# A change to a kernel

A Trainium2 kernel in raw Bass. Each change is traced through the code before it is run; then its result is given, and at the end why.

## The inputs

From the reference program:

~~~python
D_MODEL = 1024
BATCH = 1
SEQ = 512
DEPTH = 2
N_EVEN = (DEPTH + 1) // 2
N_ODD = DEPTH // 2
EPS = 1e-6
ROPE_THETA = 10000.0
BLOCK = 128
A_HEADS = 8
A_KV_HEADS = 2
A_GROUP = A_HEADS // A_KV_HEADS
A_HEAD_DIM = D_MODEL // 16
A_WINDOW = 128
A_WIDTH = A_HEADS * A_HEAD_DIM
A_KV_WIDTH = A_KV_HEADS * A_HEAD_DIM
B_WIDTH = D_MODEL // 2
POOL_WINDOWS = (2, 4, 8, 16)
B_GROUPS = len(POOL_WINDOWS)
B_GROUP_DIM = B_WIDTH // B_GROUPS
EVEN_IN = A_WIDTH + 2 * A_KV_WIDTH + B_WIDTH
C_HEADS = 8
C_NOPE = 64
C_ROPE = 32
C_VDIM = 64
C_Q_RANK = D_MODEL // 4
C_KV_RANK = D_MODEL // 8
C_WIDTH = C_HEADS * C_VDIM
D_WIDTH = D_MODEL // 2
D_BLOCKS = 8
D_BLOCK_DIM = D_WIDTH // D_BLOCKS
CONV_WIDTH = 4
LRU_C = 8.0
ODD_IN = C_Q_RANK + C_KV_RANK + C_ROPE + 2 * D_WIDTH
D_FF = 4 * D_MODEL
F32 = jnp.float32
DEPTH_2 = 1
PLE_DIM = 256
D_MIX = D_MODEL
HEAD_DIM = 64
RMS_EPS = 1e-6
CONV_W = D_MIX // 4
CONV_K = 3
NSA_HEADS = 6
NSA_KV_HEADS = 2
NSA_GROUP = NSA_HEADS // NSA_KV_HEADS
def setup_inputs(seed=0):
    out = dict(first_inputs(seed))
    for name, value in second_inputs(seed + 1).items():
        if name != "x":
            out[name + "_2"] = value
    return out
def setup_inputs(seed=0):
    import zlib
    import numpy as np
    out = dict(_drawn_inputs(seed))
    spreads = {}
    factors = {'e_norm_mix': 4.451,
     'e_sink': 8.0,
     'e_pool_scale': 4.474,
     'o_norm_mix': 3.407,
     'o_g_cq': 8.0,
     'o_g_ckv': 8.0,
     'o_conv_b': 10.306,
     'o_lru_ba': 64.0,
     'o_lru_bx': 64.0,
     'final_norm': 7.958,
     'conv_b_2': 28.294,
     'norm_mlp': 6.632,
     'norm_mix_2': 5.162,
     'cmp_pe_2': 23.27,
     'p_2': 8.0,
     'w_ple_gate_2': 8.0,
     'w_ple_proj_2': 8.0}
    for name, (base, spread) in spreads.items():
        noise = np.random.default_rng([zlib.crc32(name.encode()), seed]).standard_normal(out[name].shape)
        drawn = base * np.exp(spread * noise) if base else spread * noise
        out[name] = __import__('jax').numpy.asarray(drawn.astype(out[name].dtype))
    for name, factor in factors.items():
        out[name] = (out[name] * factor).astype(out[name].dtype)
    return out
~~~

## The kernel

This version passes the check below. Parts that the changes do not touch are left out, as marked.

~~~python
from contextlib import ExitStack
import concourse.bass as bass
import numpy as np
from concourse import mybir
F32 = mybir.dt.float32
F32R = mybir.dt.float32r
ALU = mybir.AluOpType
ACT = mybir.ActivationFunctionType
AX = mybir.AxisListType.X
P = 128
SEQ = 512
D = 1024
KT = D // P
TT = SEQ // P
FF = 4 * D
SUBS = 8
# ... lines 17 to 20 left out
LRU_C = 8.0
# ... lines 22 to 31 left out
BESIDE_EVEN = ("ein", "pool", "eout_a")
# ... lines 33 to 36 left out
                    ("qr", 1, 1, 0), ("qn", 2, 1, 2), ("kn", 2, 1, 4), ("qn", 3, 2, 0), ("kn", 3, 2, 2)]}
MLA_BLOCKS = {"mq": 1, "mv": 3}
RANKS = {"qr": 2, "qn": 2, "kn": 1, "v": 1}
MLA_FIRST = 4
BESIDE_MLA = ("lru", 0), ("lru", 1), ("mattn", 0)
BEHIND_MLA = ("lru", 2), ("lru", 3), ("mattn", 1), ("mattn", 2), ("mattn", 3)
LRU_UNITS = [0, 4, 1, 5, 2, 6, 3, 7]
Z_HOSTS = [27, 21, 24, 11, 12, 28, 22, 25, 29, 23, 26, 13, 17, 14, 15, 16, 8, 9, 18, 19, 20, 30, 31, 32,
           10, 6, 7, 2, 4, 3, 5, 0, 1]
assert sorted(Z_HOSTS) == list(range(33))
Z_ASIDES = {4: ((1, "turn27"),), 7: ((4, "turn28"),), 10: ((4, "turn29"),), 11: ((4, "hid0"),), 14: ((4, "hid1"),),
            15: ((4, "turn14"),), 16: ((1, "gates"), (5, "cmp")), 17: ((4, "turn16"),),
# ... lines 49 to 54 stand in the diff
            for at, aside in Z_ASIDES.get(n, ()):
                if at == k:
                    yield "aside", n, aside
            yield "product", n, k
        if n in Z_PARTS:
            yield "part", n, Z_PARTS[n]
def z_order():
    out = []
    for kind, n, what in z_work():
        if kind == "aside":
            out.append(what)
        elif kind == "product" and what == KT - 1:
            out.append(Z_HOSTS[n])
        elif kind == "part" and what[1] == 3:
            out.append(f"part{what[0]}")
# ... lines 70 to 76 left out
STAGES = [("ein", 10, 8), ("pool", 4, 1), ("eout_a", 8, len(OUT_EARLY)), ("eout", 8, len(OUT_LATE)), ("up0", 32, 8), ("down0", 8, 32),
# ... lines 78 to 90 left out
LATE = {"eout": OUT_LATE, "oout_b": BEHIND_MLA}
LATE_BANKS = (2, 3, 0, 1)
def block_ends():
    out, used = [], 0
    for name, tiles, k in STAGES:
        ends, s, t = {}, SUB0[name], TILE0[name]
        if name == "zin":
            for i, host in enumerate(Z_HOSTS):
                out.append(("tile", t + Z_ORDER.index(host) + 1))
                if i in Z_PARTS:
                    kv, part = Z_PARTS[i]
                    if part == 3:
                        out.append(("tile", t + Z_ORDER.index(f"part{kv}") + 1))
# ... lines 104 to 120 left out
        for b in range(SUB0[name] // SUBS, -(-end // SUBS)):
            last = min(SUBS * (b + 1), end) - 1
            if last in ends:
                out.append(("tile", ends[last]))
# ... lines 125 to 130 left out
SPLITS = [("even", 8), ("pool", (0, 1)), ("eattn", (0,)), ("pool", (2, 3)), ("eattn", (1,)), ("eattn", (2, 3)),
          ("mlp0", 8), ("odd", 8), ("cq", 2),
# ... lines 133 to 139 left out
NORMS = [("even", 8), ("mlp0", 8), ("odd", 8), ("cq", 2), ("ckv", 1), ("mlp1", 8), ("final", 16),
# ... lines 141 to 146 left out
PARAM_COLS = [("g_even", 8), ("g_mlp0", 8), ("g_odd", 8), ("g_mlp1", 8), ("g_final", 8), ("g_mix2", 8),
              ("g_out", 8), ("g_cq", 2), ("g_ckv", 1), ("pool_scale", 4), ("conv_w", 16), ("conv_b", 4),
              ("gate_b", 16), ("lam", 8), ("conv2_w", 6), ("conv2_b", 2), ("pe", 64), ("sink", 8), ("pool_edge", 64),
# ... lines 150 to 171 left out
UNIT0 = {"even": 0, "mla": len(EVEN), "last": len(EVEN) + len(MLA)}
# ... lines 173 to 183 left out
    for step in range(n_steps):
        events = []
        for stage, i, k in work[at:at + e_pace(step)]:
# ... lines 187 to 201 left out
def o_steps(n_steps):
    work, done, blocks, at, ends = o_work(), [], [], 0, 0
    for step in range(n_steps):
        events = []
        for stage, i, k in work[at:at + o_pace(step)]:
            if stage == "mv":
                kind, n, block, sub = MLA_TILES["mv"][i]
                last = k == RANKS[kind] - 1
                ends += last and (i + 1 == NTILES["mv"] or MLA_TILES["mv"][i + 1][2] > block)
            else:
                last = k == len(BESIDE_MLA) - 1
                ends += (i * len(BESIDE_MLA) + k) % SUBS == SUBS - 1
            if last:
# ... lines 215 to 225 left out
def z_steps(n_steps):
    work = [w for w in z_work(HEAD)] + [("out2", i, k) for i, k in OUT2_HEAD]
    done, blocks, at, ends = [], [], 0, HEAD
    for step in range(n_steps):
        names, left = [], pace(step)
        while at < len(work) and left:
# ... lines 232 to 237 left out
            if kind == "product" and what == KT - 1:
                names.append(Z_HOSTS[n])
                ends += 1
            if kind == "part":
                ends += 1
                if what[1] == 3:
                    names.append(f"part{what[0]}")
# ... lines 245 to 248 left out
def program(nc, x_t, stream, params, consts, ropes, p_t, out_t):
    with ExitStack() as ctx:
# ... lines 251 to 256 left out
        opA = nc.alloc_sbuf_tensor_at("opA", [P, 2, KT, SEQ], F32R, offset=base)
        op_any = nc.alloc_sbuf_tensor_at("op_any", [P, 49, SEQ], F32R, offset=base)
        opC = nc.alloc_sbuf_tensor_at("opC", [P, 2, KT, SEQ], F32R, offset=base + 33 * SEQ * 4)
        x = sb("x", [P, KT, SEQ])
# ... lines 261 to 274 left out
        small = sb("small", [P, 16, 8])
# ... lines 276 to 285 left out
        acc_full, z_ready = sem("acc_full"), sem("z_ready")
# ... lines 287 to 289 left out
        x_in = [sem(f"x_in{m}") for m in range(KT)]
        par_in, con_in, rope_in, p_in = (sem(s) for s in ("par_in", "con_in", "rope_in", "p_in"))
# ... lines 292 to 301 left out
        lam_act, sp_made = sem("lam_act"), sem("sp_made")
# ... lines 303 to 312 left out
        def g(name, i=0, n=1):
            return par[:, PCOL[name][0] + i:PCOL[name][0] + i + n]
        ident = c("ident")
        def square_sum(name, m=0):
            return rms[:, 1 if name == "cq" or name == "final" and m % 2 == 0 else 2, :]
        def z(i, layer):
            return arena[:, i + 16 * (layer % 2), :]
        def Z(layer):
            return lambda i: z(i, layer)
        z0, z1, z2 = Z(0), Z(1), Z(2)
        splits = {}
        def place(name, op, first, n):
            for i in range(n):
                splits[name, i] = (op[:, 0, first + i, :], op[:, 1, first + i, :])
        for name, op, first, n in (
                ("even", opC, 0, 8),
                ("mlp0", opA, 0, 8), ("odd", opA, 0, 8), ("mlp1", opC, 0, 8), ("mix2", opC, 0, 8),
                ("conv2", opC, 0, 2), ("nsa2", opC, 4, 1), ("ple", opA, 0, 8)):
            place(name, op, first, n)
# ... lines 332 to 353 left out
        RMS_ORDER = NORM | {"mix2": NORM["final"], "final": NORM["mix2"]}
# ... lines 355 to 371 left out
        def z_banks():
            t0, held, out = TILE0["zin"], {}, {}
            for n in range(HEAD):
                out[Z_HOSTS[n]] = (4 + (t0 + n) % 4, None)
                held[4 + (t0 + n) % 4] = z_tile(Z_HOSTS[n])
# ... lines 377 to 387 left out
        def down_bank(layer, m):
            return bank[4 + (TILE0[f"down{layer}"] + m) % 4 if m < 4 else m - 4]
# ... lines 390 to 393 left out
        def unit(u, family):
            if family == "even":
# ... lines 396 to 411 left out
            if "r" in u:
# ... lines 413 to 415 left out
                return dict(qk=[(z2(8 + u["r"])[b, P * qt:P * (qt + 1)],
# ... lines 417 to 421 left out
                            out=(b.start, P * qt), gate=gates[:, col:col + 1], first=br == 0, last=br == 2)
# ... lines 423 to 429 left out
        FAMILY = {"even": [unit(u, "even") | {"group": u["group"]} for u in EVEN],
                  "mla": [unit(u, "mla") | {"group": u["group"]} for u in MLA],
                  "last": [unit(u, "last") | {"group": u["group"]} for u in LAST]}
        GROUP0 = {"even": 0, "mla": 4}
        def out_bank(family, group):
            return LAST_BANK[group] if family == "last" else (GROUP0[family] + group) % 2
# ... lines 436 to 446 left out
        def _(sp):
            for what, n in (("x", 0), ("w", 0), ("x", 1), ("w", 1), ("w", 2), ("x", 2), ("x", 3), ("w", 3)):
                if what == "x":
                    sp.dma_start(x[:, n, :], x_t[P * n:P * (n + 1), :]).then_inc(x_in[n], 16)
# ... lines 451 to 456 left out
            for m in range(KT):
                sp.wait_ge(y_ready, m + 1)
                sp.dma_start(out_t[P * m:P * (m + 1), :], arena[:, m, :]).then_inc(stored, 16)
            sp.wait_ge(stored, 16 * KT)
# ... lines 461 to 468 left out
        def _(pe):
# ... lines 470 to 475 left out
            def product(out, slot, k, hi, lo, first, last):
                wh, wl = w_hi[:, slot, P * k:P * (k + 1)], w_lo[:, slot, P * k:P * (k + 1)]
                pe.matmul(out, wh, hi, start=first, stop=False)
                pe.matmul(out, wh, lo, start=False, stop=False)
                return pe.matmul(out, wl, hi, start=False, stop=last)
            def head(stage, op, norm, after_down=False):
                t0, b0 = TILE0[stage], SUB0[stage] // SUBS
                for k in range(KT):
                    need_split(op, k)
                    for i in range(HEAD):
                        if k == 0:
                            if t0 + i >= 4:
                                pe.wait_ge(z_ready, t0 + i - (7 if after_down else 3))
                            pe.wait_ge(lo_made, b0 + i + 1)
# ... lines 490 to 500 stand in the diff
                count = subs or (lambda i: nsub)
                end = s + sum(count(i) for i in range(ntiles))
                s += SUBS * headed
                for i in range(headed, ntiles):
                    t = t0 + i
                    pe.wait_ge(z_ready, t - 3)
                    for k in range(count(i)):
                        if s % SUBS == 0:
                            pe.wait_ge(lo_made, s // SUBS + 1)
                        hi, lo = operand(i, k)
                        mm = product(bank[4 + t % 4][:, 0:n], s // SUBS % RING, s % SUBS, hi, lo, k == 0, k == count(i) - 1)
# ... lines 512 to 522 left out
            def norm_sums(name):
                pe.wait_ge(sq_used, SQ0[name] + NORM_TILES[name])
                kinds = 2 if name == "final" else 1
                for col in range(TT * kinds):
                    t = col % TT
                    mm = pe.matmul(bank[2 if name == "ckv" else 0][:, col:col + 1],
                                   square_sum(name, col // TT)[:, P * t:P * (t + 1)], c("ones"),
                                   start=col == 0, stop=col == TT * kinds - 1, skip_group_check=True)
                mm.then_inc(sums_full, 1)
            def norm_spread(name):
                pe.wait_ge(rtok_ready, NORM[name] + 1)
                if name == "final":
                    pe.wait_ge(rms_ready, RMS_ORDER[name])
                for t in range(TT):
                    mm = pe.matmul(bank[3 if name == "ckv" else 1][:, P * t:P * (t + 1)], rtok[:, NORM[name], t:t + 1].broadcast_to([P, P]), ident,
                                   start=True, stop=True)
                mm.then_inc(rms_full, 1)
            turn_count = [0]
            def rotate(n, tile, ready, rot, m, b):
                pe.wait_ge(z_ready, ready)
# ... lines 543 to 545 left out
            def turn_values(tiles):
                for tile, ready in tiles:
                    pe.wait_ge(z_ready, ready)
# ... lines 549 to 554 left out
            def attention(family, beside=lambda step: None, fill=lambda step: None):
                units, u0 = FAMILY[family], UNIT0[family]
                pairs = len(units) // 2
                def scores(p):
# ... lines 559 to 561 left out
                    for part in range(parts):
                        for i in (2 * p, 2 * p + 1):
                            u = units[i]
                            mm = pe.matmul(bank[2 + i % 2][:, 0:u["n"]], *u["qk"][part], start=part == 0, stop=part == parts - 1)
                            if part == parts - 1:
                                mm.then_inc(s_full, 1)
                def values(p):
# ... lines 569 to 571 left out
                    if family == "last" and i in (0, 8, 16, DILATED):
                        pe.wait_ge(z_ready, z_tile("turn16" if i == DILATED else f"turn{27 + i // 8}") + 1)
                    if family == "last" and group and units[i - 1]["group"] != group:
                        pe.wait_ge(o_out, (0, 1, 2, 2, 3, 4)[group])
                    elif family != "last" and group >= 2 and units[i - 1]["group"] != group:
                        pe.wait_ge(split_lo, SPLIT_AT["eattn" if family == "even" else "mattn", group - 2] + 1)
                    count = len(units[i]["v"])
                    for b in range(count):
                        for half in range(2):
# ... lines 581 to 583 left out
                            mm = pe.matmul(into[at:at + 64, col:col + P], u["v"][b], tmp[0:kw, 4 + half, P * b:P * (b + 1)],
                                           start=(b == 0 and u.get("first", True)),
                                           stop=(b == count - 1 and u.get("last", True)), skip_group_check=True)
# ... lines 587 to 604 left out
                        values(step - VALUE_LAG)
                    if 0 <= step - TURN_LAG < pairs:
                        turns(step - TURN_LAG)
                    fill(step)
            def mlp(layer):
                op, arena0 = f"mlp{layer}", 16 * ((layer + 1) % 2)
                t0, b0 = TILE0[f"up{layer}"], SUB0[f"up{layer}"] // SUBS
                def up(i, j):
                    t = RING * i + (t0 + j)
                    pe.wait_ge(z_ready, t - 3)
                    pe.wait_ge(lo_made, RING * i + (b0 + j + 1))
                    for k in range(KT):
# ... lines 617 to 623 stand in the diff
                    for j in range(RING):
                        up(i, j)
                b1 = b0 + FF // P
                t1 = t0 + FF // P
                def down(i, j, first, last):
                    pe.wait_ge(lo_made, RING * i + (b1 + j + 1))
                    pe.wait_ge(mlp_lo, RING * i + (layer * FF // P + j + 1))
                    for m in (4, 5, 6, 7, 0, 1, 2, 3) if first else range(KT):
                        if first and m == 0:
                            pe.wait_ge(z_ready, t1)
                        mm = product(down_bank(layer, m)[:, :], (b1 + j) % RING, m, mlp_op[:, 0, j % 2, :], mlp_op[:, 1, j % 2, :], first, last)
                        if last:
                            mm.then_inc(acc_full, 1)
                    if not last:
                        mm.then_inc(block_used, 1)
                for j in range(RING):
                    down(0, j, j == 0, False)
                with pe.Fori(1, FF // P // RING - 1) as i:
                    for j in range(RING):
                        down(i, j, False, False)
# ... lines 644 to 650 stand in the diff
            def e_product(stage, i, k):
                t, count = TILE0[stage] + i, {a: n for a, _, n in STAGES}[stage]
                s = SUB0[stage] + i * count + k
                if k == 0 and t >= 4:
                    pe.wait_ge(z_ready, t - 1)
                if s % SUBS == 0 or k == 0:
                    pe.wait_ge(lo_made, s // SUBS + 1)
                what = ("even", k) if stage == "ein" else ("pool", i) if stage == "pool" else OUT_EARLY[k]
                if what[0] == "pooled":
                    pe.wait_ge(z_ready, TILE0["pool"] + what[1] + 1)
                else:
# ... lines 662 to 667 left out
            for k in range(E_AHEAD):
                if k in (2, 5):
                    rotate_even(k // 3)
                e_product("ein", HEAD, k)
# ... lines 672 to 680 left out
            def beside_even(step):
                if step == 1:
                    turn_values([(z0(5), TILE0["ein"] + EIN.index(5) + 1)])
# ... lines 684 to 689 left out
            attention("even", beside_even, fill_even)
            def late(stage, family):
                t0, s0, n = TILE0[stage], SUB0[stage], len(LATE[stage])
                for at, (i, k) in enumerate(late_order(n)):
                    s = s0 + at
                    if k == 0 and i < 4:
                        pe.wait_ge(z_ready, t0 + i - (1 if i < 2 else 3))
                    if k == 0 and i == 4:
                        pe.wait_ge(masked, UNIT0[family] + len(FAMILY[family]))
                    if s % SUBS == 0:
                        pe.wait_ge(lo_made, s // SUBS + 1)
                    need_split(*LATE[stage][k])
                    into = bank[4 + (t0 + i) % 4 if i < 4 else LATE_BANKS[i - 4]][:, :]
                    mm = product(into, s // SUBS % RING, s % SUBS, *splits[LATE[stage][k]], k == 0, k == n - 1)
                    if k == n - 1:
                        mm.then_inc(acc_full, 1)
                    elif s % SUBS == SUBS - 1:
                        mm.then_inc(block_used, 1)
# ... lines 708 to 714 stand in the diff
                    norm_sums("ckv")
                if i == 6:
                    norm_spread("cq")
                    norm_spread("ckv")
                    rotate(5, key_rope, TILE0["oin"] + 4, c("rot_mla"), P, 2)
            linear("oin", split_operand("odd"), after=between_oin, headed=HEAD)
            def lru_operand(at):
                def operand(i, k):
                    need_split("xc", at + i // 4)
                    return splits["xc", at + i // 4]
                return operand
            linear("lru_a", lru_operand(0))
            linear("oin_b", split_operand("odd"))
# ... lines 728 to 793 left out
            head("zin", "mix2", "final", after_down=True)
# ... lines 795 to 800 left out
            def fold(kv):
                pe.wait_ge(z_ready, z_tile(f"part{kv}") + 1)
# ... lines 803 to 843 left out
            def part(n, kv, j):
# ... lines 845 to 861 left out
            def out2_part(i, k, first, last):
                b = SUB0["out2"] // SUBS + i
                if first:
# ... lines 865 to 868 left out
                    elif i == 3:
                        pe.wait_ge(masked, UNIT0["last"] + len(LAST))
# ... lines 871 to 873 left out
                mm = product(out2_bank(i)[:, :], b % RING, k, *out2_operand(i, k), first, last)
                if last:
                    mm.then_inc(acc_full, 1)
            def z_fill():
                for kind, n, what in z_work(HEAD):
# ... lines 879 to 881 left out
                    if kind == "part":
                        part(n, *what)
                    else:
# ... lines 885 to 890 left out
                        mm = product(bank[Z_BANK[host][0]][:, :], b % RING, what, *splits["mix2", what], what == 0, what == KT - 1)
                        if what == KT - 1:
# ... lines 893 to 898 left out
            for k in range(KT):
                if k == KT // 2:
                    norm_spread("mix2")
                next(filling)
            def fill_last(step):
                for _ in range(pace(step) - (KT if step == 0 else 0)):
                    next(filling, None)
            def beside_last(step):
                if step == 1:
                    norm_spread("final")
# ... lines 909 to 918 left out
            attention("last", beside_last, fill_last)
            for i in range(HEAD):
                out2_part(i, 4, False, True)
            for i in range(HEAD, KT):
                for k in range(KT):
                    out2_part(i, k, k == 0, k == KT - 1)
# ... lines 925 to 932 left out
            norm_sums("out")
            norm_spread("out")
        @block.scalar
        def _(act):
# ... lines 937 to 959 left out
            def norm(name, gain, ready, next_stage):
                for m in range(KT):
                    ready(m)
                    hi_of(name, m, x[:, m, :], g(gain, m))
                    square(name, m, x[:, m, :])
                prepare(SUB0[next_stage] // SUBS + HEAD)
                if name == "even":
                    act.wait_ge(con_in, 16)
                root(name, D)
# ... lines 969 to 1004 left out
            def mlp(layer):
                t0, b0 = TILE0[f"up{layer}"], SUB0[f"up{layer}"] // SUBS
                arena0 = 16 * ((layer + 1) % 2)
                used0 = BLOCK_END[b0 + FF // P][1] - 1
                def ahead(i, j, base, first=False):
                    b = base + j + RING - 1
                    act.wait_ge(raw_in[b % RING], 16 * i + 16 * (b // RING + 1))
                    if base == b0 or first:
                        act.wait_ge(acc_full, RING * i + (TILE0[f"up{layer}"] + base - b0 + j))
# ... lines 1014 to 1016 left out
                def up(i, j, prepared_ahead=False):
                    if not prepared_ahead:
                        ahead(i, j, b0)
                    t = RING * i + (t0 + j)
                    act.wait_ge(acc_full, t + 1)
                    act.wait_ge(z_ready, t - 1)
                    nc.scalar.activation(tmp[:, j % 2, :], bank[4 + (t0 + j) % 4][:, :], ACT.Relu).then_inc(relu_made, 1)
# ... lines 1024 to 1028 left out
                b1, t1, k0 = b0 + FF // P, t0 + FF // P, layer * FF // P
                src = arena[:, arena0:arena0 + FF // P, :].rearrange("p a b -> p (a b)")
                for k in range(2):
                    act.wait_ge(z_ready, t0 + k + 1)
# ... lines 1033 to 1056 left out
            nc.scalar.activation(small[:, 0, :], g("lam", 0, 8), ACT.Abs).then_inc(lam_act, 1)
            act.wait_ge(lam_act, 1)
            nc.scalar.activation(small[:, 1, :], small[:, 0, :], ACT.Exp, scale=-1.0).then_inc(lam_act, 1)
            def arrived(m):
                if m < RING - 1:
                    prepare(m)
                act.wait_ge(x_in[m], 16)
                if m == 0:
                    for i in range(4, KT):
                        act.dma_start(x[:, i, :], x_t[P * i:P * (i + 1), :]).then_inc(x_in[i], 16)
                if m == 3:
                    act.dma_start(con[:, :], consts).then_inc(con_in, 16)
                    act.dma_start(rope[:, :, :], ropes[0]).then_inc(rope_in, 16)
            norm("even", "g_even", arrived, "ein")
            prepare(HEAD + RING - 1)
            def beside_even(step):
                if step >= 1:
                    for stage, i in E_DONE[step - 1]:
                        if stage == "ein" and EIN[i] in range(6, 10):
# ... lines 1076 to 1086 left out
            def even_out(k):
                group_done("even", k)
                hi_of("eattn", k, bank[(GROUP0["even"] + k) % 2][:, :])
            attention("even", even_out, beside_even, between_even)
# ... lines 1091 to 1095 left out
            norm("mlp0", "g_mlp0", eout_row, "up0")
            mlp(0)
            norm("odd", "g_odd", rows("down0"), "oin")
            b = SUB0["oin"] // SUBS
            half = len(LRU_UNITS) // 2
            def xc_hi(part):
                for i in (2 * part, 2 * part + 1):
                    act.wait_ge(src_ready, 4 + i + 1)
                    if part:
                        act.wait_ge(acc_full, TILE0["oin_b"])
                    hi_of("xc", i, z1(28 + i))
            def gates_of(part):
                t0 = TILE0["lru_b" if part else "lru_a"]
                act.wait_ge(z_ready, t0)
                for i in range(2 * half):
                    act.wait_ge(acc_full, t0 + i + 1)
                    u, kind = LRU_UNITS[half * part + i // 2], i % 2
                    nc.scalar.activation(gate_tile(kind, u), bank[4 + (t0 + i) % 4][:, :], ACT.Sigmoid,
                                         bias=g("gate_b", gate(kind, u))).then_inc(z_ready, 1)
            def decay(pos):
# ... lines 1116 to 1119 left out
                nc.scalar.activation(decay_tmp(u), gate_tile(0, u), ACT.Exp,
                                     scale=small[:, 14, u:u + 1]).then_inc(decay_made, 1)
                nc.scalar.activation(gate_tile(0, u), gate_tile(0, u), ACT.Tanh,
                                     scale=small[:, 15, u:u + 1]).then_inc(decay_made, 1)
            def betas_of(part):
                for i in range(half * part, half * (part + 1)):
# ... lines 1126 to 1128 left out
            act.wait_ge(sp_made, 2)
# ... lines 1130 to 1190 left out
            norm("mlp1", "g_mlp1", oout_row, "up1")
            mlp(1)
            act.wait_ge(src_ready, 13)
            for m in range(KT):
                act.wait_ge(z_ready, TILE0["down1"] + m + 1)
                hi_of("mix2", m, x[:, m, :], small[:, 12, m:m + 1])
                square("final", 2 * m, x[:, m, :])
                square("final", 2 * m + 1, x[:, m, :], g("g_final", m))
            prepare(SUB0["zin"] // SUBS + HEAD)
            root("final", D)
            act.wait_ge(src_ready, 14)
            nc.scalar.activation(std[:, NORM["mix2"], :], small[:, 11, 0:TT], ACT.Sqrt, bias=c("eps"),
# ... lines 1203 to 1259 left out
            attention("last", last_out, beside_last, between_last)
# ... lines 1261 to 1263 left out
            for m in range(KT):
# ... lines 1265 to 1267 left out
            for m in range(KT):
# ... lines 1269 to 1275 left out
        def _(dve):
# ... lines 1277 to 1281 left out
            def step(ins):
                dve.wait_ge(vstep, mark(ins))
            TTn, TS, STT = nc.vector.tensor_tensor, nc.vector.tensor_scalar, nc.vector.scalar_tensor_tensor
            def lo_of(name, i, src, scale=None):
# ... lines 1286 to 1290 left out
                return STT(lo, src, scale, hi.bitcast(F32), ALU.mult, ALU.subtract).then_inc(split_lo, 1)
            def inverse(name, gain=None):
                k = NORM[name]
                dve.wait_ge(std_ready, k + 1)
                if gain is None:
                    nc.vector.reciprocal(rtok[:, k, :], std[:, k, :]).then_inc(rtok_ready, 1)
                else:
                    step(nc.vector.reciprocal(small[:, 9, 0:TT], std[:, k, :]))
                    TTn(rtok[:, k, :], small[:, 9, 0:TT], gain, ALU.mult).then_inc(rtok_ready, 1)
            def rows_of(name, slot=0):
                k = RMS_ORDER[name]
                dve.wait_ge(rms_full, k + 1)
                nc.vector.tensor_copy(rms[:, slot, :], bank[3 if name == "ckv" else 1][:, :]).then_inc(rms_ready, 1)
                dve.wait_ge(rms_ready, k + 1)
            def spread(name, slot=0, gain=None):
                inverse(name, gain)
                rows_of(name, slot)
            def add_square(name, m):
                q = SQ0[name] + m
                dve.wait_ge(sq_ready, q + 1)
                total, new = square_sum(name, m), tmp[:, 4 + q % 2, :]
                if m < (2 if name == "final" else 1):
                    nc.vector.tensor_copy(total, new).then_inc(sq_used, 1)
# ... lines 1314 to 1320 stand in the diff
                        residual_tile(taken_from, step_)
                    m = step_ - ahead
                    if m < 0:
                        continue
                    if ready:
                        ready(m)
                    if name == "final":
                        lo_of("mix2", m, x[:, m, :], gain[:, m:m + 1])
                        add_square(name, 2 * m)
                        add_square(name, 2 * m + 1)
# ... lines 1331 to 1338 stand in the diff
                t = TILE0[name] + i
                dve.wait_ge(acc_full, t + 1)
                if name == "out2":
                    return bank[OUT2_BANKS[i % 4]]
                if name in LATE and i >= 4:
                    return bank[LATE_BANKS[i - 4]]
                if name in BESIDE_EVEN and t >= HEAD or name == "oout_a" or name == "mv" and i >= MLA_FIRST:
                    return bank[6 + t % 2]
                return bank[4 + t % 4]
            def scaled(name, i, out, slot=0, m=P):
                src = taken(name, i)
                TTn(out[0:m, :], src[0:m, :], rms[0:m, slot, :], ALU.mult).then_inc(z_ready, 1)
            def residual_tile(name, m):
# ... lines 1352 to 1354 left out
                TTn(x[:, m, :], src[:, :], x[:, m, :], ALU.add).then_inc(z_ready, 1)
            def rotate(n, tile, m, b, scratch):
# ... lines 1357 to 1362 left out
                TTn(tile[0:m, :], one, two, ALU.add).then_inc(roped, 1)
# ... lines 1364 to 1369 left out
            def attention(family, evacuate, beside=lambda step: None, behind=lambda step: None):
                units, u0 = FAMILY[family], UNIT0[family]
                pairs = len(units) // 2
                def reductions(p):
                    for i in (2 * p, 2 * p + 1):
# ... lines 1375 to 1378 left out
                        if at:
                            col = small[:, 13, u["sink"]:u["sink"] + 1]
# ... lines 1381 to 1383 left out
                        nc.vector.tensor_tensor_reduce(
                            tmp[:, i % 2, at:at + u["n"]], bank[2 + i % 2][:, 0:u["n"]], u["mask"], -u["scale"],
                            3e38 if u["sink"] is None else col, ALU.add, ALU.min, negm[:, i:i + 1]).then_inc(masked, 1)
                def shares(p):
                    inverted = []
                    for i in (2 * p, 2 * p + 1):
                        dve.wait_ge(exp_done, u0 + i + 1)
                        inverted.append(mark(nc.vector.reciprocal(rden[:, i:i + 1], den[:, i:i + 1])))
                    for i in (2 * p, 2 * p + 1):
# ... lines 1393 to 1395 left out
                        if u["gate"] is None:
                            TS(pr, pr, rden[:, i:i + 1], None, ALU.mult).then_inc(p_ready, 1)
                        else:
                            TS(pr, pr, rden[:, i:i + 1], u["gate"], ALU.mult, ALU.mult).then_inc(p_ready, 1)
                for step in range(pairs + VALUE_LAG):
                    beside(step)
                    if step < pairs:
                        reductions(step)
                    if 0 <= step - NORM_LAG < pairs:
                        shares(step - NORM_LAG)
                    if family != "last":
                        behind(step)
                    for k in groups_after(family, step):
                        evacuate(k)
                    if family == "last":
                        behind(step)
# ... lines 1412 to 1417 stand in the diff
                u = arena[:, arena0:arena0 + FF // P, :].rearrange("p a b -> p (a b)")
                step(TTn(rms[:, 1, :], rms[:, 0, :], rms[:, 0, :], ALU.mult))
                v0 = steps[0]
                def up(i, j):
                    dve.wait_ge(relu_made, RING * i + (layer * FF // P + j + 1))
                    TTn(tmp[:, j % 2, :], tmp[:, j % 2, :], rms[:, 1, :], ALU.mult).then_inc(vstep, 1)
                    dve.wait_ge(vstep, RING * i + (v0 + j + 1))
                    TTn(u[:, bass.ds(SEQ * RING * i + SEQ * j, SEQ)], bank[4 + (t0 + j) % 4][:, :], tmp[:, j % 2, :],
                        ALU.mult).then_inc(z_ready, 1)
                def low_part(i, j):
                    dve.wait_ge(mlp_hi, RING * i + (layer * FF // P + j + 1))
                    TTn(mlp_op[:, 1, j % 2, :], u[:, bass.ds(SEQ * RING * i + SEQ * j, SEQ)],
                        mlp_op[:, 0, j % 2, :].bitcast(F32), ALU.subtract).then_inc(mlp_lo, 1)
                with dve.Fori(0, FF // P // RING - 1) as i:
                    for j in range(RING):
                        up(i, j)
                for j in range(2):
                    low_part(0, j)
                for j in range(RING):
                    up(FF // P // RING - 1, j)
# ... lines 1438 to 1443 stand in the diff
            def cut_conv(out, src, taps, w, bias, done=None):
                at = [i for i, s in enumerate(taps) if s == 0][0]
                step(TS(out, src, w(at), bias, ALU.mult, ALU.add))
                others = [i for i, s in enumerate(taps) if s]
                for i in others:
                    a, b = max(0, -taps[i]), SEQ - max(0, taps[i])
                    ins = STT(out[:, a:b], src[:, a + taps[i]:b + taps[i]], w(i), out[:, a:b], ALU.mult, ALU.add)
                    if done is not None and i == others[-1]:
# ... lines 1452 to 1479 stand in the diff
            scaled("ein", 0, z0(EIN[0]))
            scaled("ein", 1, z0(EIN[1]))
            rotate_even(0)
            rotate_even(1)
            scaled("ein", 2, z0(EIN[2]))
            scaled("ein", 3, z0(EIN[3]))
            summed = [None] * 4
            def window_sums(grp):
                u, (one, two) = pool_in[grp], pool_sums
                step(TTn(one[:, 1:SEQ + 16], u[:, 0:SEQ + 15], u[:, 1:SEQ + 16], ALU.add))
                a, b, lo, hi = one, two, 1, SEQ + 16
                for k in range(grp):
                    h = 1 << k
                    lo, hi = lo + h, hi - h
                    step(TTn(b[:, lo:hi], a[:, lo - h:hi - h], a[:, lo + h:hi + h], ALU.add))
                    a, b = b, a
                summed[grp] = a
            def window_means(grp):
# ... lines 1498 to 1501 left out
                STT(u[:, 8:SEQ + 8], total[:, 8:SEQ + 8], 0.5 ** (grp + 1), u[:, 8:SEQ + 8], ALU.mult,
                    ALU.subtract).then_inc(src_ready, 1)
            def behind_even(s):
# ... lines 1505 to 1508 left out
                for stage, i in E_DONE[s - 1] if s else ():
                    if stage == "ein" and EIN[i] in range(6, 10):
                        lo_of("pool", EIN[i] - 6, pool_in[EIN[i] - 6][:, 8:SEQ + 8])
                for stage, i in E_DONE[s]:
                    if stage == "eout_a":
                        residual_tile("eout_a", i)
                    elif stage == "pool":
# ... lines 1516 to 1518 left out
                        STT(lo, src[:, :], g("pool_scale", i), hi.bitcast(F32), ALU.mult, ALU.subtract).then_inc(z_ready, 1)
                    elif EIN[i] in range(6, 10):
                        grp = EIN[i] - 6
                        scaled("ein", i, pool_in[grp][:, 8:SEQ + 8])
                        dve.wait_ge(z_ready, TILE0["ein"] + i + 1)
                        window_sums(grp)
                        window_means(grp)
                    else:
                        scaled("ein", i, z0(EIN[i]))
            def even_out(k):
                src = group_bank("even", k)
                lo_of("eattn", k, src[:, :])
            attention("even", even_out, behind=behind_even)
            norm("mlp0", "g_mlp0", taken_from="eout")
            mlp(0)
            norm("odd", "g_odd", taken_from="down0")
# ... lines 1535 to 1538 left out
            def lru_decay(pos):
# ... lines 1540 to 1542 left out
                step(STT(r, e, 1.0, r, ALU.add, ALU.mult))
                STT(r, e, 1.0, r, ALU.add, ALU.mult).then_inc(beta_sq, 1)
            def states(u):
                return decay_tmp(u) if u < 4 else gate_tile(1, u)
            def lru_scan(pos, done=None):
# ... lines 1548 to 1553 left out
                ins = nc.vector.tensor_tensor_scan(states(u)[:, back], decay_tmp(u)[:, back], ig[:, back], 0.0,
                                                   ALU.mult, ALU.add)
# ... lines 1556 to 1560 left out
            def lru_sum(j):
                step(TTn(decay_tmp(j), decay_tmp(j), states(4 + j), ALU.add))
# ... lines 1563 to 1580 left out
            STT(z1(2), z1(2), g("g_ckv"), rms[:, 2, :], ALU.mult, ALU.mult).then_inc(ckv_scaled, 1)
# ... lines 1582 to 1634 left out
            TTn(small[:, 12, :], g("g_final", 0, 8), g("g_mix2", 0, 8), ALU.mult).then_inc(src_ready, 1)
            norm("mlp1", "g_mlp1", taken_from="oout_b")
            mlp(1)
            def second_norm():
                first = rtok[:, NORM["final"], :]
                step(TTn(small[:, 11, 4:8], first, first, ALU.mult))
                TTn(small[:, 11, 0:TT], small[:, 11, 4:8], bank[0][:, TT:2 * TT], ALU.mult).then_inc(src_ready, 1)
            norm("final", small[:, 12, :], taken_from="down1")
            inverse("final")
            dve.wait_ge(rtok_ready, NORM["final"] + 1)
            second_norm()
            spread("mix2", gain=rtok[:, NORM["final"], :])
            def code_positions(kv):
                for half in range(2):
# ... lines 1649 to 1653 left out
                    TTn(coded[i][:, 0:CMP_STRIDE * n].rearrange("p (n i) -> p n i", i=CMP_STRIDE),
                        z2(11 + kv)[:, CMP_STRIDE * half:].rearrange("p (n i) -> p n i", i=CMP_STRIDE),
                        code.broadcast_to([P, n, CMP_STRIDE]), ALU.add).then_inc(src_ready, 1)
# ... lines 1657 to 1659 left out
            def evict(name):
                dve.wait_ge(acc_full, z_tile(name) + 1)
                src = bank[1 if str(name).startswith("part") else Z_BANK[name][0]]
                if name == "gates":
                    step(TS(gates[:, :], src[:, 0:TT * 32], 1.0, 0.25, ALU.add, ALU.mult))
                    TS(gates[:, 0:18:3], gates[:, 0:18:3], c("late"), None, ALU.mult).then_inc(z_ready, 1)
                elif name == "cmp":
                    mark(TS(cmpk[:, :], src[:, 0:32], 0.5, None, ALU.mult))
                    TS(cmpv[:, :], src[0:32, P:2 * P], 0.5, None, ALU.mult).then_inc(z_ready, 1)
# ... lines 1669 to 1687 left out
            def after_evict(name):
                m = {12: 0, 28: 1, 22: 2, 25: 3, 29: 4, 23: 5, 26: 6, 13: 7}.get(name)
                if m is not None:
                    STT(x[:, m, :], x[:, m, :], g("g_final", m), rms[:, 1, :], ALU.mult, ALU.mult)
# ... lines 1692 to 1700 left out
                if name == "turn14":
                    for kv in range(2):
                        dve.wait_ge(hid_sig, kv + 1)
                        STT(hid[:, kv, :], hid[:, 2 + kv, :], 1.0, hid[:, kv, :], ALU.add, ALU.mult).then_inc(hid_made, 1)
                if name == "lse2":
                    share_of_groups()
                if name == 32:
                    dve.wait_ge(lse_exp, 2)
                    step(TTn(z2(28), z2(24), z2(25), ALU.add))
                    dve.wait_ge(lse_exp, 3)
                    TTn(z2(28), z2(28), z2(26), ALU.add).then_inc(ls_max, 1)
# ... lines 1712 to 1726 left out
                if name == 1:
                    dve.wait_ge(z_ready, z_tile(1) + 1)
                    for j in range(2):
                        dve.wait_ge(silu_done, 7 + j)
                        step(TTn(z2(4 + j), z2(4 + j), z2(j), ALU.mult))
                        STT(z2(4 + j), z2(4 + j), 0.5, z2(6 + j), ALU.mult, ALU.mult).then_inc(src_ready, 1)
            def last_out(k):
                src = group_bank("last", k)
# ... lines 1735 to 1740 left out
            def gate_of(name):
                n = SILU.index(name)
                dve.wait_ge(silu_made, n + 2)
                STT(z2(name), half_tanh[n % len(half_tanh)], 1.0, z2(name), ALU.add, ALU.mult).then_inc(silu_done, 1)
            def behind_last(s):
                if s == 1:
                    rows_of("final", 1)
# ... lines 1748 to 1761 left out
                for k in groups_after("last", s - 1):
# ... lines 1763 to 1769 left out
            attention("last", last_out, behind=behind_last)
# ... lines 1771 to 1774 left out
            for m in range(KT):
                residual_tile("out2", m)
                lo_of("ple", m, x[:, m, :])
            for m in range(KT):
# ... lines 1779 to 1783 left out
                TTn(x[:, m, :], x[:, m, :], tmp[:, 2, :], ALU.add).then_inc(z_ready, 1)
                if m:
                    add_square("out", m - 1)
            add_square("out", KT - 1)
            k = NORM["out"]
            dve.wait_ge(std_ready, k + 1)
            nc.vector.reciprocal(rtok[:, k, :], std[:, k, :]).then_inc(rtok_ready, 1)
            dve.wait_ge(rms_full, k + 1)
            for m in range(KT):
                STT(arena[:, m, :], x[:, m, :], g("g_out", m), bank[1][:, :], ALU.mult, ALU.mult).then_inc(y_ready, 1)
# ... lines 1794 to 1818 left out
def weight_stream(a):
    span = lambda lo, n: list(range(lo, lo + n))
    out = []
    ein = heads(4, 4) + span(512, 768)
    out.append(padded(sub_blocks(a["e_w_in"][0], ein)[EIN]))
# ... lines 1824 to 1829 left out
    def mlp(layer):
        out.append(padded(sub_blocks(a["w_mlp1"][layer])))
        out.append(padded(sub_blocks(a["w_mlp2"][layer]).transpose(1, 0, 2, 3)))
# ... lines 1833 to 1866 left out
    for i in range(len(Z_HOSTS)):
        out.append(padded(tiles[i]))
        if i in Z_PARTS:
            kv, part = Z_PARTS[i]
            out.append(padded(compression[kv][SUBS * part:SUBS * (part + 1)]))
# ... lines 1872 to 1878 left out
def small_params(a):
# ... lines 1880 to 1883 left out
    parts = dict(g_even=tiles(a["e_norm_mix"][0]), g_mlp0=tiles(a["norm_mlp"][0]), g_odd=tiles(a["o_norm_mix"][0]),
# ... lines 1885 to 1887 left out
                 gate_b=tiles(bias), lam=tiles(a["o_lru_lambda"][0]), conv2_w=tiles(a["conv_w_2"][0]),
# ... lines 1889 to 1891 left out
def small_consts():
# ... lines 1893 to 1901 left out
    for first, half, which in ((0, 32, 0), (64, 32, 0), (0, 16, 1), (32, 16, 1), (64, 16, 1), (96, 16, 1)):
        for i in range(half):
            rot[which, first + half + i, first + i] = -1.0
            rot[which, first + i, first + half + i] = 1.0
# ... lines 1906 to 1913 left out
def rope_tables():
    out = np.zeros((2, P, 2, SEQ), np.float32)
    for layer, first, half, n in ((0, 0, 32, 4), (1, 0, 16, 8)):
        inv = np.float32(10000.0) ** (-np.arange(half, dtype=np.float32) / np.float32(half))
        ang = np.arange(SEQ, dtype=np.float32)[None] * inv[:, None]
        for j in range(n):
            out[layer, first + half * j:first + half * (j + 1), 0] = np.cos(ang)
            out[layer, first + half * j:first + half * (j + 1), 1] = np.sin(ang)
# ... lines 1922 to 1940 left out
~~~

## The check

Each version is built for the chip and then run in the instruction-level simulator with its race detector on. The run must end, and the outputs must be finite and agree with the reference within bounds. A version can fail by a data race, a semaphore race, a deadlock, NaN or inf, wrong values, a read of memory that it has not written, or a refusal by the build. The simulator fills memory that was never written with NaN and refuses most reads of bytes that still belong to an earlier tile. The race detector takes semaphore waits and drains, with what follows from them, as order. Queue order serves between TensorE's matmuls and transposes, except in the row-tile case below; on another engine it does not order a compute instruction's write after an earlier compute instruction's read, whatever the distance. It also counts as data races, when nothing orders them, two engines on one PSUM bank and 32-partition quadrant, reads included; two matmuls from different row tiles of one tiling mode into one bank and quadrant; and two Pool instructions in which different Q7 cores both read or both write the same 16 partitions, the cores being counted from each operand's start partition. A wait on an engine's compute instruction covers its earlier compute instructions. Most reads of SBUF or PSUM bytes last written under another tensor's name are refused, padding included.

## Change 1, to the kernel above

~~~diff
--- before.py
+++ after.py
@@ -49,6 +49,7 @@
             19: ((4, "lse0"),), 20: ((4, "lse1"),), 21: ((4, "lse2"),)}
 Z_PARTS = {6: (0, 0), 7: (0, 1), 8: (0, 2), 9: (0, 3), 10: (1, 0), 11: (1, 1), 12: (1, 2), 13: (1, 3)}
 HEAD = 3
+HEAD_SUMS, HEAD_SPREAD = 5, 6
 def z_work(first=0):
     for n in range(first, len(Z_HOSTS)):
         for k in range(KT):
@@ -490,11 +491,14 @@
                         mm = product(bank[4 + (t0 + i) % 4][:, :], (b0 + i) % RING, k, *splits[op, k], k == 0, k == KT - 1)
                         if k == KT - 1:
                             mm.then_inc(acc_full, 1)
-                if after_down:
-                    pe.wait_ge(z_ready, t0)
-                if stage == "ein":
-                    pe.wait_ge(con_in, 16)
-                norm_sums(norm)
+                    if k == HEAD_SUMS:
+                        if after_down:
+                            pe.wait_ge(z_ready, t0)
+                        if stage == "ein":
+                            pe.wait_ge(con_in, 16)
+                        norm_sums(norm)
+                    if k == HEAD_SPREAD:
+                        norm_spread(norm)
             def linear(name, operand, n=SEQ, subs=None, after=None, headed=0):
                 t0, s, ntiles = TILE0[name], SUB0[name], NTILES[name]
                 nsub = {a: k for a, _, k in STAGES}[name]
@@ -617,7 +621,6 @@
                         mm = product(bank[4 + (t0 + j) % 4][:, :], (b0 + j) % RING, k, *splits[op, k], k == 0, k == KT - 1)
                     mm.then_inc(acc_full, 1)
                 head(f"up{layer}", op, op, after_down=True)
-                norm_spread(op)
                 for j in range(HEAD, RING):
                     up(0, j)
                 with pe.Fori(1, FF // P // RING) as i:
@@ -644,7 +647,6 @@
                 for j in range(RING):
                     down(FF // P // RING - 1, j, False, j == RING - 1)
             head("ein", "even", "even")
-            norm_spread("even")
             def rotate_even(n):
                 i = EVEN_ROTATED[n]
                 rotate(n, z0(i), TILE0["ein"] + EIN.index(i) + 1, c("rot_even"), P, (2, 3, 1, 0, 1)[n])
@@ -708,7 +710,6 @@
             late("eout", "even")
             mlp(0)
             head("oin", "odd", "odd", after_down=True)
-            norm_spread("odd")
             def between_oin(i):
                 if i == 4:
                     norm_sums("cq")
@@ -1314,7 +1315,7 @@
                 else:
                     dve.wait_ge(sq_used, q)
                     TTn(total, total, new, ALU.add).then_inc(sq_used, 1)
-            def norm(name, gain, ready=None, taken_from=None, before_spread=None):
+            def norm(name, gain, ready=None, taken_from=None):
                 ahead = {"down0": 2, "down1": 2, "eout": 1, "oout_b": 1}.get(taken_from, 0)
                 for step_ in range(KT + ahead):
                     if taken_from and step_ < KT:
@@ -1331,8 +1332,6 @@
                     else:
                         lo_of(name, m, x[:, m, :], g(gain, m))
                         add_square(name, m)
-                if before_spread:
-                    before_spread()
                 if name != "final":
                     spread(name)
             def taken(name, i):
@@ -1412,6 +1411,27 @@
             def group_bank(family, k):
                 dve.wait_ge(pv_done, UNIT0[family] + last_of(family, k) + 1)
                 return bank[out_bank(family, k)]
+            def log_decay(part):
+                terms = 10
+                def horner(first, last):
+                    for k in range(first, last - 1, -1):
+                        step(TTn(small[:, 6, :], small[:, 6, :], small[:, 5, :], ALU.mult))
+                        step(TS(small[:, 6, :], small[:, 6, :], 1.0 / (2 * k + 1), None, ALU.add))
+                if part == 0:
+                    dve.wait_ge(lam_act, 2)
+                    step(TS(small[:, 2, :], small[:, 1, :], 2.0, None, ALU.add))
+                    step(nc.vector.reciprocal(small[:, 3, :], small[:, 2, :]))
+                    step(TTn(small[:, 4, :], small[:, 3, :], small[:, 1, :], ALU.mult))
+                    step(TTn(small[:, 5, :], small[:, 4, :], small[:, 4, :], ALU.mult))
+                    step(TS(small[:, 6, :], small[:, 5, :], 1.0 / (2 * terms + 1), 1.0 / (2 * terms - 1), ALU.mult, ALU.add))
+                    horner(terms - 2, 4)
+                else:
+                    horner(3, 0)
+                    step(TTn(small[:, 7, :], small[:, 6, :], small[:, 4, :], ALU.mult))
+                    step(TS(small[:, 8, :], g("lam", 0, 8), -1.0, 0.0, ALU.mult, ALU.max))
+                    step(STT(small[:, 9, :], small[:, 7, :], 2.0, small[:, 8, :], ALU.mult, ALU.add))
+                    TS(small[:, 14, :], small[:, 9, :], -LRU_C, None, ALU.mult).then_inc(sp_made, 1)
+                    TS(small[:, 15, :], small[:, 9, :], -LRU_C / 2, None, ALU.mult).then_inc(sp_made, 1)
             def mlp(layer):
                 t0 = TILE0[f"up{layer}"]
                 arena0 = 16 * ((layer + 1) % 2)
@@ -1438,6 +1458,8 @@
                 steps[0] += FF // P
                 for j in range(2, RING):
                     low_part(0, j)
+                    if layer == 0:
+                        log_decay(j - 2)
                 with dve.Fori(1, FF // P // RING) as i:
                     for j in range(RING):
                         low_part(i, j)
@@ -1452,28 +1474,12 @@
                         ins.then_inc(done, 1)
                     else:
                         step(ins)
-            def log_decay():
-                dve.wait_ge(lam_act, 2)
-                step(TS(small[:, 2, :], small[:, 1, :], 2.0, None, ALU.add))
-                step(nc.vector.reciprocal(small[:, 3, :], small[:, 2, :]))
-                step(TTn(small[:, 4, :], small[:, 3, :], small[:, 1, :], ALU.mult))
-                step(TTn(small[:, 5, :], small[:, 4, :], small[:, 4, :], ALU.mult))
-                terms = 10
-                step(TS(small[:, 6, :], small[:, 5, :], 1.0 / (2 * terms + 1), 1.0 / (2 * terms - 1), ALU.mult, ALU.add))
-                for k in range(terms - 2, -1, -1):
-                    step(TTn(small[:, 6, :], small[:, 6, :], small[:, 5, :], ALU.mult))
-                    step(TS(small[:, 6, :], small[:, 6, :], 1.0 / (2 * k + 1), None, ALU.add))
-                step(TTn(small[:, 7, :], small[:, 6, :], small[:, 4, :], ALU.mult))
-                step(TS(small[:, 8, :], g("lam", 0, 8), -1.0, 0.0, ALU.mult, ALU.max))
-                step(STT(small[:, 9, :], small[:, 7, :], 2.0, small[:, 8, :], ALU.mult, ALU.add))
-                TS(small[:, 14, :], small[:, 9, :], -LRU_C, None, ALU.mult).then_inc(sp_made, 1)
-                TS(small[:, 15, :], small[:, 9, :], -LRU_C / 2, None, ALU.mult).then_inc(sp_made, 1)
             dve.wait_ge(par_in, 16)
             TS(small[:, 13, :], g("sink", 0, 8), -1.0, None, ALU.mult)
             for i in range(4):
                 nc.vector.memset(pool_in[i][:, 0:8], 0.0)
                 nc.vector.memset(pool_in[i][:, SEQ + 8:], 0.0)
-            norm("even", "g_even", lambda m: dve.wait_ge(x_in[m], 16), before_spread=log_decay)
+            norm("even", "g_even", lambda m: dve.wait_ge(x_in[m], 16))
             def rotate_even(n):
                 rotate(n, z0(EVEN_ROTATED[n]), P, (2, 3, 1, 0, 1)[n], (more[:, 2, :], more[:, 3, :]))
             dve.wait_ge(rope_in, 16)
~~~

### Trace

**Step 1. The diff in order.**
- Constants: `HEAD_SUMS, HEAD_SPREAD = 5, 6` are added.
- `head`: `norm_sums(norm)` and its two waits (`z_ready` at `t0`, `con_in`) move into the `k` loop after the `k == 5` products. `norm_spread(norm)` is added after `k == 6`. This touches PSUM banks 0 and 1, `sums_full` and `rms_full`.
- `mlp` on PE, the code after `head("ein", ...)`, and the code after `head("oin", ...)`: three explicit `norm_spread` calls go.
- DVE `norm`: the `before_spread` hook goes.
- DVE `log_decay(part)`: now split in two; it touches `small` columns 1 to 9, 14 and 15, `lam_act`, `sp_made`, `vstep`.
- DVE `mlp`: calls `log_decay(j - 2)` for layer 0.
- The old `log_decay` is removed, and `norm("even", ...)` loses its hook argument.

**Step 2. The head for "ein".** Could sums at `k == 5` starve anything?

PE finishes products 0 to 5 for three tiles, then waits for `sq_used` to reach `SQ0["even"] + 8`. On ACT, `norm` issues `hi_of` and `square` for m = 0..7, each behind `ready(m)`, which at m < RING-1 includes `prepare(m)`. On DVE, `lo_of` and `add_square` run for all eight m without a printed wait on products 6 or 7. So the eighth square arrives.

`con_in` comes from an ACT DMA issued at m = 3. ACT then reaches `prepare(SUB0 // SUBS + HEAD)`, whose body is left out; for "ein" that is block 3, and the same call preceded `root` before the change. `root` makes `std_ready`, DVE's `inverse` makes `rtok_ready`, and PE meets that wait after `k == 6`. The chain runs forward.

**Step 3. Banks during the head.** Tiles t0..t0+2 accumulate in `bank[4 + (t0 + i) % 4]`, so banks 4 to 7. Sums go to bank 0 and spread to bank 1. The `start=True` of those matmuls clears written-bits only of its own 2 KiB bank, as the Trainium skill's PSUM page states for `first_mm`. The open groups in banks 4 to 7 keep their bits.

Banks 0 to 3 hold down tiles 4 to 7 beforehand (`else m - 4`), and for "eout" the banks of `LATE_BANKS`. `pe.wait_ge(z_ready, t0)` still precedes `norm_sums`, so every earlier tile has been read out. On DVE those residual tiles precede the last `lo_of`, and none asks for products 6 or 7. No conflict appears.

**Step 4. The removed spreads against the callers of `head`.** The printed callers are:
- `head(f"up{layer}", op, op, after_down=True)`, whose norm is "mlp0" or "mlp1"; its explicit spread is removed.
- `head("ein", "even", "even")`; its spread is removed.
- `head("oin", "odd", "odd", after_down=True)`; its spread is removed.
- `head("zin", "mix2", "final", after_down=True)`.

The fourth had no spread right behind it. Its later spreads stay where they were: `norm_spread("mix2")` in the filling loop at `k == KT // 2`, and `norm_spread("final")` in `beside_last` at step 1. The new line `if k == HEAD_SPREAD: norm_spread(norm)` has no condition on the stage. In "zin", at k = 6, it therefore issues `norm_spread("final")`. Are its waits satisfiable there?

**Step 5. The waits in "zin" by number.** In `NORMS` the order is even 0, mlp0 1, odd 2, cq 3, ckv 4, mlp1 5, final 6. "mix2" is on the unprinted remainder of that list, so with positions as indices it is at least 7. `RMS_ORDER` swaps the two: "mix2" takes 6 and "final" takes `NORM["mix2"]`.

Before "zin", the spreads issued are even, mlp0, odd, cq, ckv, mlp1: `rms_full` is 6. The matching `rows_of` calls bring `rms_ready` to 6.

PE at k = 6 in `norm_spread("final")`:
- `pe.wait_ge(rtok_ready, NORM[name] + 1)` needs 7. DVE's `inverse("final")` supplies it, because `norm_sums("final")` ran at k = 5 and ACT's `root("final", D)` follows. It passes.
- `pe.wait_ge(rms_ready, RMS_ORDER[name])` needs at least 7, while the value is 6.

**Step 6. Who can raise `rms_ready` to 7?** DVE proceeds through `second_norm()` and `spread("mix2", gain=...)`. Its `rows_of("mix2")` first does `dve.wait_ge(rms_full, k + 1)` with k = 6, so it needs `rms_full` at 7. Only `norm_spread` increments `rms_full`: the seventh increment was to be `norm_spread("mix2")`, which stands after `head("zin", ...)` in PE's program. The new call's own `mm.then_inc(rms_full, 1)` lies behind the blocked wait.

DVE's `rows_of("final", 1)` is later still, in `behind_last` at s = 1. PE waits for DVE, and DVE waits for an instruction behind PE's wait. No other printed line increments either semaphore. The cycle does not depend on timing.

**Step 7. `log_decay` in `mlp(0)`.** Does the split keep arithmetic and marks? With `terms = 10` the old loop ran k = 8..0; now part 0 runs 8..4 and part 1 runs 3..0, in the same order.

`RING` is on a line left out. Four slots fit `HEAD` = 3, the four initial weight loads and the four rotating banks, giving j = 2, 3 and parts 0, 1. `steps[0] += FF // P` precedes the calls, so each `step` counts past the loop's `vstep` increments. The later `Fori` uses only `mlp_hi` and `mlp_lo`.

`small[:, 1, :]` is written by ACT before `lam_act` reaches 2, which part 0 waits for. Columns 2 to 8 are written before they are read, each through `step`. `sp_made` reaches 2 before ACT's `act.wait_ge(sp_made, 2)`, which comes after `mlp(0)`. Column 9 is reused only by `inverse` with a gain, much later on the same engine and behind many waits. Nothing here fails.

**Step 8. Weighing.** The first four heads (ein, up0, oin, up1) work with the moved sums and spread. The fifth caller's norm argument makes PE issue the "final" spread before the "mix2" spread it must follow, and PE and DVE then stop on every schedule. Nothing met earlier shows a race, an illegal operand or an unwritten read. The one unprinted support is the position of "mix2" in `NORMS`; the printed prefix leaves it only positions after "final". The forecast is a deadlock at the "zin" head.

Verdict before the run: it deadlocks (chance of passing: 3 in 100).

### Result

The version deadlocked.

~~~text
DeadlockException: Deadlock detected!
simulate(): machine quiescent with 43 timeline(s) still parked — deadlock:
  core 0 I-10216: parked on SemWait { wait: SyncWait { sync_type: semaphore, id: 105, ant_name: Some("lo_made"), wait_mode: sem_ge_reg, wait_value: None, wait_reg: Some("SP_tmp_80") }, receive_overhead_ns: 0 }
  core 0 I-143: parked on SemWait { wait: SyncWait { sync_type: semaphore, id: 104, ant_name: Some("hi_made"), wait_mode: sem_ge_reg, wait_value: None, wait_reg: Some("Pool_tmp_140") }, receive_overhead_ns: 35 }
  core 0 I-3394: parked on SemWait { wait: SyncWait { sync_type: semaphore, id: 117, ant_name: Some("rms_ready"), wait_mode: sem_ge_imm, wait_value: Some(7), wait_reg: None }, receive_overhead_ns: 29 }
~~~

## Trying a fix

Steps 4 to 6 found it: `rms_ready` at 7 is the wait of `norm_spread("final")`, issued in "zin" by the unconditional `HEAD_SPREAD` line. The three lines shown of 43 name no other cause. Only heads whose norm equals their operand need the early spread.

~~~diff
--- before.py
+++ after.py
@@ -498,5 +498,5 @@
                             pe.wait_ge(con_in, 16)
                         norm_sums(norm)
-                    if k == HEAD_SPREAD:
+                    if k == HEAD_SPREAD and norm == op:
                         norm_spread(norm)
             def linear(name, operand, n=SEQ, subs=None, after=None, headed=0):
~~~

The "zin" head again issues only the sums, and the later calls spread "mix2" before "final", so `rms_full` and `rms_ready` count as before the change. The four other heads pass `norm == op` and keep one early spread each. The moved sums in "zin" remain at `k == 5`, and bank 0 stays untouched until its readers. A race in left-out lines or a fault hidden behind the deadlock is the remaining risk, judged small. Chance of passing: 92 in 100.

The patched version passed the check.

The run confirms that the condition `norm == op` cures the fault: the check passes with the split `log_decay` and the sums at `k == HEAD_SUMS` in all five heads. Nothing is over-ordered. The patch gives up only the early spread in "zin", which the code cannot serve there, and the other printed callers need no mending. The patched version was not run on a chip.

## Why change 1 failed

The rule comes from the code: a queue that waits for a count cannot get past it if the increment that completes the count depends, directly or through another engine, on an instruction behind that wait. Before the change, `head` ended at `norm_sums(norm)`, and "final" was spread only in `beside_last`, after "mix2". A chip would hang too (not run), since the cycle lies in the program's own semaphore waits.

The trace in hindsight. The forecast was right, by the real cause. Step 4 decided it, by listing the callers of `head` and finding that "zin" passes "final"; steps 5 and 6 closed the cycle, and all three hold.

Step 5 bounded the position of "mix2" as at least 7 because part of `NORMS` is left out; the message's 7 settles it. Step 8 called that position the one unprinted support, which is too few: the count of 6 in `rms_ready` also rests on left-out lines, those that hold DVE's `rows_of` for "cq" and "ckv" and any others that might raise it. The wait parked at 7 shows that nothing raised it further. Step 7 inferred four for `RING`, whose definition is not printed. Step 2 leaned on the unprinted body of `prepare`. The patched version keeps the split `log_decay`, the moved sums for all five heads and the moved spreads for the other four, and it passes, so in the simulator none of these doubts turned into a fault.

To carry over. When a call is folded into a helper shared by several stages, list every caller and compare the order of the counted semaphore waits and increments that each one then produces, above all where one caller had deliberately delayed that call.
